# A change to a kernel

A Trainium2 kernel in raw Bass. Each change is traced through the code before it is run; then its result is given, and at the end why.

## The inputs

From the reference program:

~~~python
D_MODEL = 1024
BATCH = 1
SEQ = 512
DEPTH = 1
DA_HEADS = 8
DA_DH = 64
DA_QK = DA_HEADS * 2 * DA_DH
DA_V = DA_HEADS * 2 * DA_DH
DA_QBLOCK = 128
ROPE_THETA = 10000.0
GDN_HEADS = 8
GDN_DK = 128
GDN_DV = 128
GDN_QK = GDN_HEADS * GDN_DK
GDN_VW = GDN_HEADS * GDN_DV
GDN_CONV_DIM = 2 * GDN_QK + GDN_VW
CONV_K = 5
GDN_CHUNK = 64
N_EXPERTS = 16
EXPERT_FF = 2048
CAP_FACTOR = 2
NORM_EPS = 1e-6
IN_WIDTH = 2 * DA_QK + DA_V + GDN_CONV_DIM + GDN_VW + 4 * GDN_HEADS + 2 * D_MODEL
CHUNK = 64
Q_BLOCK = 128
A_HEADS = 4
A_HEAD_DIM = 128
A_WIDTH = A_HEADS * A_HEAD_DIM
A_KV_RANK = 128
IDX_HEADS = 8
IDX_DIM = 64
TOPK_MAX = 256
B_HEADS = 4
B_KEY_DIM = 128
B_VAL_DIM = 128
B_WIDTH = B_HEADS * B_VAL_DIM
B_FORGET = B_HEADS * B_KEY_DIM
D_MIX = A_WIDTH + B_WIDTH
REL_BUCKETS = 32
REL_MAX_DIST = 256
DEEPNORM_ALPHA = (2.0 * DEPTH) ** 0.25
DEEPNORM_BETA = (8.0 * DEPTH) ** -0.25
LN_EPS = 1e-5
RMS_EPS = 1e-6
D_IN_PROJ = int(sum(n for _, n in _SPLITS))
def setup_inputs(seed=0):
    out = dict(first_inputs(seed))
    for name, value in second_inputs(seed + 1).items():
        if name != "x":
            out[name + "_2"] = value
    return out
def setup_inputs(seed=0):
    import zlib
    import numpy as np
    out = dict(_drawn_inputs(seed))
    spreads = {}
    factors = {'gdn_norm_w': 5.323,
     'lambda_q1': 5.717,
     'lambda_k1': 8.0,
     'subln_w': 4.576,
     'norm2_w': 4.173,
     'norm_f_w': 2.734,
     'w_uk_2': 3.175,
     'kv_norm_g_2': 8.0,
     'rel_bias_2': 8.0,
     'lb_logits_2': 4.594,
     'hgrn_norm_g_2': 5.81,
     'ln_b_2': 2.87}
    for name, (base, spread) in spreads.items():
        noise = np.random.default_rng([zlib.crc32(name.encode()), seed]).standard_normal(out[name].shape)
        drawn = base * np.exp(spread * noise) if base else spread * noise
        out[name] = __import__('jax').numpy.asarray(drawn.astype(out[name].dtype))
    for name, factor in factors.items():
        out[name] = (out[name] * factor).astype(out[name].dtype)
    return out
~~~

## The kernel

This version passes the check below. Parts that the changes do not touch are left out, as marked.

~~~python
import math
from contextlib import ExitStack
import numpy as np
import concourse.bass as bass
from concourse import mybir
F32 = mybir.dt.float32
ALU = mybir.AluOpType
ACT = mybir.ActivationFunctionType
AX = mybir.AxisListType.X
P = 128
S = 512
NT = S // P
D = 1024
KD = D // P
HEADS = 8
# ... lines 16 to 21 left out
SLAB = 4096
QA, KA, VA, QKVG, ZG, AB = 0, 1024, 2048, 3072, 6144, 7168
GATE_A, GATE_G = 7200, 8224
A_Q, A_CKV, A_IQ, A_IK, A_IW, A_GATE, B_Q, B_F, B_I, B_GATE = 0, 512, 640, 1152, 1216, 1224, 1736, 2248, 2760, 3272
# ... lines 26 to 31 left out
REL = 640
# ... lines 33 to 72 left out
    def __call__(self, ins, sem=None, last=True):
        sem = self.own if sem is None else sem
# ... lines 75 to 79 left out
def build(nc, io):
    ctx = ExitStack()
    counts = {}
    with ctx:
# ... lines 84 to 86 left out
        def sem(name):
            return cleared.pop(0) if cleared else ctx.enter_context(nc.semaphore(name))
# ... lines 89 to 102 left out
        HT = sb("HT", KD * S)
        SL = [sb(f"SL{i}", SLAB) for i in range(4)]
        R12 = sb("R12", 2 * SLAB)
        R = [None, R12[:, 0:SLAB], R12[:, SLAB:2 * SLAB]] + [sb(f"R{i}", SLAB) for i in range(3, 7)]
# ... lines 107 to 109 left out
        hT = HT[:, :].rearrange("p (k s) -> p k s", k=KD)
# ... lines 111 to 134 left out
        PS = [ctx.enter_context(nc.psum_tensor(f"PS{i}", [P, 512], F32)) for i in range(8)]
        dve_link, act_link, pool_link = sem("dve_link"), sem("act_link"), sem("pool_link")
# ... lines 137 to 148 left out
        def rsqrt(a, out, sums, scale, done, factor=0, eps=0):
            a(nc.scalar.activation(out, sums, ACT.Ln, scale=scale, bias=bias[:, eps:eps + 1]))
            a(nc.scalar.activation(out, out, ACT.Exp, scale=-0.5, bias=bias[:, factor:factor + 1] if factor else 0.0), done)
        slab_in = [sem(f"slab_in{i}") for i in range(8)]
        slab_n = [0] * 8
        SLB = SL + R[1:5]
# ... lines 155 to 160 left out
        def slab(slot, k=KD, cols=512):
            return SLB[slot][:, 0:k * cols].rearrange("p (k n) -> p k n", k=k)
# ... lines 163 to 167 left out
        proj_done, proj_evac, raw_turned, rope_done = sem("proj_done"), sem("proj_evac"), sem("raw_turned"), sem("rope_done")
# ... lines 169 to 183 left out
        H2, K2 = S // 2, KD // 2
        LO, HI, KLO, KHI = slice(0, H2), slice(H2, S), slice(0, K2), slice(K2, KD)
        SEVEN = 7
        M1, M6, M2, M7, M5, M4, M3 = range(SEVEN)
        OPENS = (M1, M6, M5)
        def quarter(reg, i):
            return reg[:, i * K2 * H2:(i + 1) * K2 * H2].rearrange("p (k n) -> p k n", k=K2)
        def left_of(src, s1, s2, s3, s4):
            return {M1: src[:, KLO, LO], M2: src[:, KHI, LO], M3: s4, M4: src[:, KHI, HI], M5: s1, M6: s2, M7: s3}
        def right_of(w, t1_, t2_):
            return {M1: w[:, KLO, LO], M2: w[:, KHI, LO], M3: w[:, KHI, HI], M4: w[:, KLO, LO], M5: t1_, M6: t2_, M7: w[:, KLO, HI]}
        def bank2(ap):
            return ap.rearrange("p (g n) -> p g n", g=2)
# ... lines 197 to 199 left out
        one_, sixth, seventh = bank2(R[6][:, 512:1024]), bank2(R[5][:, 1024:1536]), bank2(R[5][:, 1536:2048])
# ... lines 201 to 298 left out
                def product(i, p):
                    slot = (i + 1) % 4
                    x_, w = left1[p], right_of(slab(slot), T1_, T2_)[p]
                    bank_ = PS[2 * (i % 2) + p % 2]
                    if p == M1:
                        pe.wait_ge(slab_in[slot], 16 * ((i + 1) // 4 + 1))
                        if i >= 2:
                            pe.wait_ge(st_dve, 5 * (i - 1))
                        else:
                            pe.wait_ge(proj_evac, NT)
                    elif p == M6:
                        pe.wait_ge(st_sum, 2)
                        pe.wait_ge(st_t, 4 * i + 2)
                    elif p == M2:
                        pe.wait_ge(st_act, 2 * i + 1)
                    elif p == M7:
                        pe.wait_ge(st_sum, 3)
                        pe.wait_ge(st_t, 4 * i + 3)
                        pe.wait_ge(st_dve, 5 * i + 1)
                    elif p == M5:
                        pe.wait_ge(st_act, 2 * i + 2)
                    elif p == M4:
                        pe.wait_ge(st_t, 4 * i + 4)
                        pe.wait_ge(st_dve, 5 * i + 2)
                    else:
                        pe.wait_ge(st_sum, 4)
                        pe.wait_ge(st_dve, 5 * i + 3)
                    for g in range(2):
                        cols = slice(g * P, (g + 1) * P)
                        for k in range(K2):
                            lhs, rhs = (w[:, k, cols], x_[:, k, :]) if i < NST - 1 else (x_[:, k, cols], w[:, k, :])
                            m = pe.matmul(bank2(bank_[:, :])[:, g, :], lhs, rhs, start=(p in OPENS and g == k == 0), stop=(k == K2 - 1), skip_group_check=True)
                    m.then_inc(st_done, 1)
# ... lines 332 to 624 left out
        p3_done, conv_done, silu_done, sq3, ss3, rstd3, qk_norm, tr3, tr3_evac = [
            sem(n) for n in ("p3_done", "conv_done", "silu_done", "sq3", "ss3", "rstd3", "qk_norm", "tr3", "tr3_evac")]
# ... lines 627 to 855 left out
        with nc.Block() as block:
# ... lines 857 to 874 left out
            def _(pe):
                def rows(n):
                    for q, d, c, heads, B, W in each(n):
                        if n:
                            pe.wait_ge(E4["XL_ready"], q - 1)
                        for i, h in enumerate(heads):
                            col = c * 16 + d * 8 + h
# ... lines 882 to 1136 left out
            def _(dve):
# ... lines 1138 to 1158 left out
                def states(n, d_):
                    for q, d, c, heads, B, W in each(n):
# ... lines 1161 to 1163 left out
                        for i, h in enumerate(heads):
                            col = c * 16 + d * 8 + h
# ... lines 1166 to 1256 left out
            def dest5(i, row, col):
                dst = sg[:, 4 * i:4 * i + 4, :] if i < 2 else gate_pr
# ... lines 1259 to 1295 left out
            PROJ2 = [("b_f", B_F), ("b_q", B_Q), ("a_iq", A_IQ), ("b_i", B_I), ("a_q", A_Q), ("a_gate", A_GATE), ("b_gate", B_GATE)]
# ... lines 1297 to 1308 left out
            after2 = {}
# ... lines 1310 to 1372 left out
            def _(pool):
                g = G_()
                sub = nc.gpsimd.tensor_tensor
                for i in (2, 3):
                    slot, (sm, val) = w5[i]
                    w = slab(slot)
                    t1_, t2_ = wsum5[i]
# ... lines 1380 to 1393 left out
            def _(pe):
# ... lines 1395 to 1399 left out
                def product(i, p):
                    slot, (sm, val) = w5[i]
                    x_, w = left5[i // 2][p], right_of(slab(slot), *wsum5[i])[p]
                    aside = i == 0 and p == M2
                    bank_ = bank2(PS[2 if aside else 2 * (i % 2) + p % 2][:, :])
                    sums_, wsum, wsums_ = 4 * (i // 2), (q_wt, q_t)[i // 2], 4 * (i % 2)
                    if p == M1:
                        pe.wait_ge(sm, val)
                        if i == 0:
                            pe.wait_ge(E4["ex_out"], len(EXTRA) - 2)
                            pe.wait_ge(E4["ex_dve"], len(EXTRA) - 2 - KD)
                        if i == 1:
                            pe.wait_ge(q_dve, dve5(0, "11"))
                        if i >= 2:
                            pe.wait_ge(q_dve, dve5(i - 2, "12"))
                            pe.wait_ge(E4["og_ready"], HEADS)
                    elif p == M6:
                        pe.wait_ge(q_sum, sums_ + 2)
                        pe.wait_ge(wsum, wsums_ + 2)
                    elif p == M2:
                        if not aside:
                            pe.wait_ge(q_act, act5(i, "one"))
                    elif p == M7:
                        pe.wait_ge(q_sum, sums_ + 3)
                        pe.wait_ge(wsum, wsums_ + 3)
                        pe.wait_ge(q_dve, dve5(i, "sixth"))
                    elif p == M5:
                        if i == 0:
                            pe.wait_ge(q_act, act5(i, "one"))
                        elif i == 1:
                            pe.wait_ge(q_act, act5(i, "11"))
                        else:
                            pe.wait_ge(q_dve, dve5(i, "11"))
                    elif p == M4:
                        pe.wait_ge(wsum, wsums_ + 4)
                        pe.wait_ge(q_dve, dve5(i, "seventh"))
                    else:
                        pe.wait_ge(q_sum, sums_ + 4)
                        pe.wait_ge(q_dve, dve5(i, "22"))
                    for g in range(2):
                        for k in range(K2):
                            m = pe.matmul(bank_[:, g, :], w[:, k, g * P:(g + 1) * P], x_[:, k, :], start=((aside or p in OPENS) and g == k == 0),
                                          stop=(k == K2 - 1), skip_group_check=True)
                    m.then_inc(q_done, 1)
# ... lines 1444 to 1523 left out
                def wide(banks, x, part):
                    toks = slice(x % 2 * CAP, (x % 2 + 1) * CAP)
                    for j in range(4):
# ... lines 1527 to 1530 left out
                        for k in range(2):
                            first, last = j == 0 and k == 0, j == 3 and k == 1
# ... lines 1533 to 1548 left out
                def down(x, n):
# ... lines 1550 to 1560 left out
                    for k in range(4):
                        hk = HTE[:, c0 + k, half * CAP:(half + 1) * CAP]
                        first, last = n == 0 and k == 0, n == 3 and k == 3
# ... lines 1564 to 1605 left out
            def _(act):
# ... lines 1607 to 1614 left out
                def first(i):
                    act.wait_ge(q_done, done5(i, M1))
                    if i == NQ - 1:
                        act.wait_ge(merge5, 3)
                    a(nc.scalar.activation(dest5(i, 1, 0), bank2(PS[2 * (i % 2)][:, :]), ACT.Copy), q_act)
                def corner(i):
                    act.wait_ge(q_done, done5(i, M2))
                    a(nc.scalar.activation(dest5(i, 0, 0), bank2(PS[2 * (i % 2)][:, :]), ACT.Copy), q_act)
# ... lines 1623 to 1660 left out
                for x in range(NE):
                    for j in range(2):
                        act.wait_ge(E7["used"], PER * x + 4)
                        nc.scalar.activation(SG[j], GB[j][:, :], ACT.Silu).then_inc(E7["silu"], 1)
# ... lines 1665 to 1672 left out
            def _(dve):
# ... lines 1674 to 1676 left out
                def token_sum(n, k):
                    s1, s2, s3, s4 = sum5[n]
                    a11, a12, a21, a22 = ((hT[:, KLO, LO], hT[:, KHI, LO], hT[:, KLO, HI], hT[:, KHI, HI]),
                                          (ogT[:, KLO, HI], ogT[:, KHI, HI], ogT[:, KLO, LO], ogT[:, KHI, LO]))[n]
                    out, l, r, op = ((s1, a21, a22, ALU.add), (s2, s1, a11, ALU.subtract), (s3, a11, a21, ALU.subtract),
                                     (s4, a12, s2, ALU.subtract))[k]
                    v(tt(out, l, r, op), q_sum)
                def weight_sum(i, k):
                    slot, (sm, val) = w5[i]
                    w = slab(slot)
                    t1_, t2_ = wsum5[i]
                    if k == 0:
                        dve.wait_ge(sm, val)
                    if k == 3:
                        dve.wait_ge(q_done, done5(i, M1))
                    out, l, r = ((t1_, w[:, KLO, HI], w[:, KLO, LO]), (t2_, w[:, KHI, HI], t1_),
                                 (w[:, KLO, HI], w[:, KHI, HI], w[:, KLO, HI]), (w[:, KLO, LO], w[:, KHI, LO], t2_))[k]
                    v(tt(out, l, r, ALU.subtract), q_wt)
# ... lines 1695 to 1701 left out
                def evict(i, what):
                    a_, b_ = [bank2(PS[2 * (i % 2) + n][:, :]) for n in range(2)]
                    one = dest5(i, 1, 0)
                    p, to, bank_, plus = {"11": (M2, dest5(i, 0, 0), bank2(PS[2][:, :]), one), "sixth": (M6, dest5(i, 0, 1), b_, one), "seventh": (M7, dest5(i, 1, 1), b_, one),
                                          "22": (M5, dest5(i, 1, 1), a_, dest5(i, 1, 1)), "21": (M4, one, b_, one),
                                          "12": (M3, dest5(i, 0, 1), a_, dest5(i, 0, 1))}[what]
                    dve.wait_ge(q_done, done5(i, p))
                    if what == EVICT5[i][0]:
                        dve.wait_ge(q_act, act5(i, "one"))
                    v(tt(to, bank_, plus, ALU.add), q_dve)
                def merge(i, row, col):
                    units = slice(4 * (i - 2) + 2 * col, 4 * (i - 2) + 2 * col + 2)
                    gate, to, pr = sg[:, units, tokens5(i, row)], mT[:, units, tokens5(i, row)], dest5(i, row, col)
                    if (row, col) == (0, 0):
                        dve.wait_ge(gate5, i - 1)
                        dve.wait_ge(q_done, done5(i, M2))
# ... lines 1718 to 1759 left out
                dve.wait_ge(q_done, done5(1, M4))
# ... lines 1761 to 1817 left out
                for q in range(NPAIR):
# ... lines 1819 to 1821 left out
                    for e in range(2):
                        x = 2 * q + e
                        for j in range(2):
                            dve.wait_ge(E7["used"], PER * x + 8)
# ... lines 1826 to 1829 left out
                        dve.wait_ge(E7["used"], PER * x + 12)
# ... lines 1831 to 1843 left out
            E8 = {n: sem("f_" + n) for n in ("o_done", "add", "rstd", "x", "t_done", "t_evac", "high", "misc", "free")}
            def r4(ap):
                return ap.rearrange("p (h s) -> p h s", h=4)
            c16 = lambda ap: ap.rearrange("p (a t) -> p a t", a=16)
            aqT, qlT = r4(R[1][:, 0:2048]), r4(R[1][:, 2048:4096])
            iqT, ikz = r4(R[2][:, 0:2048]), (R[2][:, 2048:2560], R[2][:, 2560:3072])
# ... lines 1850 to 1859 stand in the diff
            E9 = {n: sem("g_" + n) for n in names}
            UNITS = []
# ... lines 1862 to 1867 stand in the diff
            score = [R[6][:, 1536 + i * 512:2048 + i * 512] for i in range(3)]
            rel2 = [R[6][:, 3072 + i * 512:3584 + i * 512] for i in range(2)]
# ... lines 1870 to 1874 left out
            E10 = {n: sem("i_" + n) for n in ("dot", "relu", "used", "f", "fr", "out", "in")}
            ITEMS = [(t, h) for t in range(1, NT) for h in range(8)]
            FB = [SL[2][:, 0:2048], SL[2][:, 2048:4096]]
# ... lines 1878 to 1885 left out
            E12 = {n: sem("k_" + n) for n in ("diff", "reset", "F", "Q", "K", "s", "sc", "e", "qe", "kd", "t", "te", "o", "oe", "u", "S", "sq", "ss", "rs", "n", "el")}
# ... lines 1887 to 1890 left out
            wo_in = [sem(f"wo_in{n}") for n in range(2)]
            BIAS0, LEVEL0, TURN, SCAN0, C_TURN, SUMS = 1, 8, 17, 18, 21, 22
# ... lines 1893 to 1896 left out
            def misc(b):
                return PS[6 + b][:, 0:2 * MISC].rearrange("p (t n) -> p t n", t=2)
            junk = R[5][:, 0:D]
            DOTS = {12: 3, 13: 3, 14: 2, 16: 4, 17: 4, 18: 2, 19: 2, 20: 2, 21: 2}
            def dots_after(n):
                first = sum(c for u, c in DOTS.items() if u < n)
                return range(first, first + DOTS.get(n, 0))
# ... lines 1904 to 1906 left out
            def _(sp):
                sp.wait_ge(*clean[0])
                for i in range(2):
# ... lines 1910 to 1922 stand in the diff
                            sp.dma_start(bias_m[:, h, :], skew).then_inc(E10["in"], 16)
# ... lines 1924 to 1930 stand in the diff
            def _(pool):
                g = G_()
                pool.wait_ge(E7["used"], NE * PER)
                g(nc.gpsimd.memset(ikz[0][64:128, :], 0.0), E9["ikpad"])
                g(nc.gpsimd.memset(ikz[1][0:64, :], 0.0), E9["ikpad"])
# ... lines 1936 to 1948 left out
            def _(pe):
                def last_pair(t):
                    if t == 3:
                        pe.wait_ge(E8["add"], 2)
                    for half in range(2):
                        pe.matmul(pair(t)[half][:, :], STc[:, t, :], YP[:, half * 512:(half + 1) * 512], start=True, stop=True)\
                          .then_inc(E8["o_done"], 1)
                def turn_tile(t):
                    pe.wait_ge(E8["x"], t + 1)
                    if t == 3:
                        pe.wait_ge(E8["t_evac"], 1)
                    for k in range(KD):
                        m = pe.transpose(pair(t + 1)[k // 4][:, k % 4 * P:(k % 4 + 1) * P], x3[:, t, k * P:(k + 1) * P], ident)
                        if k % 4 == 3:
                            m.then_inc(E8["t_done"], 1)
                def latent(t):
                    if t == 0:
                        pe.wait_ge(consts_in, 128)
                    pe.wait_ge(E8["t_evac"], t + 1)
                    if t == 3:
                        pe.wait_ge(E8["high"], 1)
# ... lines 1970 to 1972 left out
                    m.then_inc(E8["misc"], 1)
# ... lines 1974 to 1986 left out
                def turn_ik():
                    pe.wait_ge(E8["free"], 2)
                    for t in range(NT):
                        m = pe.transpose(PS[2][0:64, t * P:(t + 1) * P], iktok[:, t, :], ident)
                    m.then_inc(E9["ikt"], 1)
                def index_dot(n):
                    t, h = ITEMS[n]
# ... lines 1994 to 2000 stand in the diff
                    pe.matmul(PS[6 + n % 2][:, 0:W], iqT[:, h // 2, t * P:(t + 1) * P], ikz[h % 2][:, 0:W],
                              start=True, stop=True).then_inc(E10["dot"], 1)
                def bias_row(h):
                    if h:
                        pe.wait_ge(E10["fr"], h)
                    else:
                        pe.wait_ge(E8["free"], 2)
                    pe.matmul(PS[6][:, :], rb[:, h:h + 1].to_broadcast([32, P]), onehot[:, 0:512], start=True, stop=True)
                    pe.matmul(PS[7][:, 0:REL - 512], rb[:, h:h + 1].to_broadcast([32, P]), onehot[:, 512:REL],
# ... lines 2010 to 2016 stand in the diff
                            if a_ % 4 == 3:
                                m.then_inc(E12["s"], 1)
# ... lines 2019 to 2029 left out
                    for a_ in range(16):
                        bank_ = PS[(2 if i % 2 else 4) + a_ // 8]
# ... lines 2032 to 2044 left out
                def scan(c):
                    if c == 0:
# ... lines 2047 to 2053 stand in the diff
                        pe.wait_ge(E12["oe"], c - 1)
                    for h in range(4):
                        a_ = 4 * h + c
# ... lines 2057 to 2065 left out
                def sums(h):
                    pe.wait_ge(E12["sq"], h + 1)
                    if h == 2:
                        pe.wait_ge(E10["relu"], len(ITEMS))
                    pe.matmul(SUM_BANK[h][:, :], ones, sq12[h], start=True, stop=True).then_inc(E12["ss"], 1)
                def c_turn():
                    pe.wait_ge(E9["c"], 4)
                    pe.wait_ge(E12["S"], NT - 1)
                    for t in range(NT):
                        m = pe.transpose(PS[4][:, t * P:(t + 1) * P], ctok[:, t, :], ident)
# ... lines 2076 to 2101 stand in the diff
                        bias_row(n - BIAS0)
                    if LEVEL0 <= n <= LEVEL0 + NL:
                        level(n - LEVEL0)
# ... lines 2105 to 2111 left out
                        q_lat(n - QLAT0)
                    if n == SUMS:
                        for h in range(4):
# ... lines 2115 to 2120 stand in the diff
                def tile(t):
                    act.wait_ge(E8["add"], 2 * t + 2)
                    a(nc.scalar.activation(junk, x3[:, t, :], ACT.Square, accum_out=stat[:, t:t + 1]))
                    rsqrt(a, stat[:, 8 + t:9 + t], stat[:, t:t + 1], 1.0 / D, E8["rstd"])
                def take_tile(t):
                    for hf in range(2 if t < 3 else 1):
                        act.wait_ge(E8["t_done"], 2 * t + hf + 1)
                        a(nc.scalar.activation(hT[:, 4 * hf:4 * hf + 4, t * P:(t + 1) * P],
                                               pair(t + 1)[hf][:, :].rearrange("p (k s) -> p k s", k=4), ACT.Copy),
# ... lines 2130 to 2138 left out
                for b in range(2):
                    act.wait_ge(E8["misc"], 2 * b + 2)
                    a(nc.scalar.activation(iktok[:, 2 * b:2 * b + 2, :], misc(b)[:, :, P:P + 64], ACT.Copy))
                    a(nc.scalar.activation(iw[:, 16 * b:16 * b + 16].rearrange("p (t n) -> p t n", t=2), misc(b)[:, :, P + 64:MISC],
                                           ACT.Copy, scale=8 ** -0.5))
                    a(nc.scalar.activation(ctok[:, 2 * b:2 * b + 2, :], misc(b)[:, :, 0:P], ACT.Copy), E8["free"])
                act.wait_ge(E9["lbd"], 1)
                a(nc.scalar.activation(lbt[:, 0:8], lbt[:, 0:8], ACT.Exp), E9["lbe"])
                act.wait_ge(E9["ikpad"], 2)
                cp = nc.scalar.activation
                def factors(i):
                    act.wait_ge(E12["diff"], i)
                    a(cp(FB[i % 2], FB[i % 2], ACT.Exp), E12["F"])
# ... lines 2152 to 2198 stand in the diff
                        a(cp(eL, c16(bb)[:, :, P - 1], ACT.Exp), E12["el"])
                        act.wait_ge(E12["diff"], NL + 1)
                        a(cp(FB[1], FB[1], ACT.Exp), E12["e"])
                    if n == TURN:
                        for u in range(4):
                            act.wait_ge(E12["t"], u + 1)
                            a(cp(KDt[:, 4 * u:4 * u + 4, :], PS[4 + u % 2][:, :].rearrange("p (a d) -> p a d", a=4), ACT.Copy), E12["te"])
# ... lines 2206 to 2212 left out
                    for m in dots_after(n):
                        W = (ITEMS[m][0] + 1) * P
                        act.wait_ge(E10["dot"], m + 1)
                        if 2 <= m < 8:
                            act.wait_ge(E10["used"], m - 1)
                        elif m >= 8:
                            act.wait_ge(E10["used"], max(8, m - 3))
# ... lines 2220 to 2232 left out
            def _(dve):
                v = V()
                tt, ts, stt = nc.vector.tensor_tensor, nc.vector.tensor_scalar, nc.vector.scalar_tensor_tensor
                def add_pair(t):
                    for half in range(2):
                        xs = x3[:, t, half * 512:(half + 1) * 512]
                        dve.wait_ge(E8["o_done"], 2 * t + half + 1)
                        v(tt(xs, xs, pair(t)[half][:, :], ALU.add), E8["add"])
                def scale(t):
                    dve.wait_ge(E8["rstd"], t + 1)
                    v(stt(x3[:, t, :], x3[:, t, :], stat[:, 8 + t:9 + t], nfrow, ALU.mult, ALU.mult), E8["x"])
# ... lines 2244 to 2247 left out
                scale(0)
                add_pair(2)
                scale(1)
# ... lines 2251 to 2276 stand in the diff
                    mid = b_[:, :, s_ - 1:s_].to_broadcast([P, 1024 // s_, s_])
                    v(tt(f_[:, :, s_:2 * s_], b_[:, :, s_:2 * s_], mid, ALU.subtract))
                    v(tt(f_[:, :, 0:s_], mid, b_[:, :, 0:s_], ALU.subtract), E12["diff"])
                def add(i):
                    if i == 0:
                        for u in range(4):
                            dve.wait_ge(E12["s"], u + 1)
                            ps, dst = PS[2 + u][:, :].rearrange("p (a t) -> p a t", a=4), sco[:, 4 * u:4 * u + 4, :]
# ... lines 2285 to 2287 left out
                    if i < NL:
# ... lines 2289 to 2293 left out
                        for b, r in enumerate(BLK):
                            dst = sco[r, :, r].rearrange("p a (n w) -> p a n w", w=2 * s_)[:, :, :, s_:2 * s_]
# ... lines 2296 to 2299 left out
                    for u in range(2):
# ... lines 2301 to 2303 left out
                        dst = sco[:, 8 * u:8 * u + 8, :].rearrange("p a (n w) -> p a n w", w=2 * s_)[:, :, :, s_:2 * s_]
                        v(tt(t_, ps, mask, ALU.mult))
                        v(tt(dst, dst, t_, ALU.add), E12["sc"])
                def weigh(n):
# ... lines 2308 to 2311 left out
                    dve.wait_ge(E10["relu"], n + 1)
# ... lines 2313 to 2316 left out
                def choose(t, r0=0, r1=TOPK // 8):
# ... lines 2318 to 2324 left out
                    if r1 == TOPK // 8:
                        v(ts(keep[:, t, 0:W], sc, -0.5 * (BIG + STRUCK), -BIG, ALU.is_gt, ALU.mult))
                def queries(i):
                    s_ = LEVELS[i - 1]
                    dve.wait_ge(E12["F"], i)
# ... lines 2330 to 2342 stand in the diff
                        for m in dots_after(LEVEL0 + i):
                            weigh(m)
                last = c16(bb)[:, :, P - 1:P].to_broadcast([P, 16, P])
                v(tt(c16(FB[1]), last, c16(bb), ALU.subtract), E12["diff"])
# ... lines 2347 to 2349 left out
                dve.wait_ge(E8["misc"], NT)
# ... lines 2351 to 2363 left out
                        sem_ = E12["S"] if h == 3 else None
# ... lines 2365 to 2369 left out
                for n in range(LEVEL0 + NL + 1, len(UNITS)):
# ... lines 2371 to 2381 left out
                    if n == TURN - 1:
                        choose(1, 10, 16)
# ... lines 2384 to 2390 stand in the diff
        pTc = [SL[3][:, 1536 + i * 512:2048 + i * 512].rearrange("p (c q) -> p c q", c=NT) for i in range(2)]
        olT = [r4(SL[3][:, 2560 + i * 512:3072 + i * 512]) for i in range(2)]
        lgrow, lbrow = R[4][:, 0:D], R[4][:, D:2 * D]
        sqr, fin = R[1][:, 0:D], R[1][:, D:2 * D]
        E11 = {n: sem("j_" + n) for n in ("s", "lm", "exp", "p", "t", "te", "o", "oe", "v", "g")}
        E13 = {n: sem("l_" + n) for n in ("og", "rows", "y", "x", "sum", "nm", "var", "out", "st")}
# ... lines 2397 to 2399 left out
        with nc.Block() as block:
# ... lines 2401 to 2484 left out
            def _(act):
                a = A()
                nc.scalar.preload_act_table_set("natural_log_exp_and_others")
                def evac(n):
# ... lines 2489 to 2532 left out
            def _(dve):
                v = V()
                tt, ts, stt = nc.vector.tensor_tensor, nc.vector.tensor_scalar, nc.vector.scalar_tensor_tensor
# ... lines 2536 to 2555 left out
                def centre(i):
# ... lines 2557 to 2559 left out
                    dve.wait_ge(E13["sum"], 2 * i + 2)
# ... lines 2561 to 2609 left out
~~~

## The check

Each version is built for the chip and then run in the instruction-level simulator with its race detector on. The run must end, and the outputs must be finite and agree with the reference within bounds. A version can fail by a data race, a semaphore race, a deadlock, NaN or inf, wrong values, a read of memory that it has not written, or a refusal by the build. The simulator fills memory that was never written with NaN and refuses most reads of bytes that still belong to an earlier tile.

## Change 1, to the kernel above

~~~diff
--- before.py
+++ after.py
@@ -1850,10 +1850,10 @@
             cT, ctok = R[2][:, 3072:3584], R[2][:, 3584:4096].rearrange("p (t r) -> p t r", t=NT)
             agT, bgT = r4(SL[2][:, 0:2048]), r4(SL[2][:, 2048:4096])
             bq, kk, bb = R[4][:, 0:2048], R[4][:, 2048:4096], R[5][:, 0:2048]
+            FB1_ = SL[2][:, 2048:4096]
             bqT, kkT, OGl, vtok = r4(bq), r4(kk), r4(bb), r4(R[5][:, 2048:4096])
             iw = gl[:, 0:32]
             lb, olb, lbt = stat[:, 12:16], stat[:, 16:20], stat[:, 20:32]
-            sig = [R[6][:, i * 512:(i + 1) * 512] for i in range(2)]
             csq = R[6][:, 1024:1536]
             iktok = R[6][:, 1024:1280].rearrange("p (t n) -> p t n", t=NT)
             names = ("p", "evac", "ikpad", "lbd", "lbe", "lb", "c_rstd", "c", "ct", "ct_evac", "ql", "ql_evac", "f", "ln", "wuv", "ikt", "ik")
@@ -1862,6 +1862,25 @@
             for i, (name, _) in enumerate(PROJ2):
                 UNITS += [(i, name, j) for j in range(4)]
             UNIT = {(name, j): n for n, (_, name, j) in enumerate(UNITS)}
+            NS5 = 3
+            FIRST = 4 * NS5
+            z_sum, z_wt, z_w4, z_done, z_act, z_dve, z_fn = [sem("z_" + n) for n in ("sum", "wt", "w4", "done", "act", "dve", "fn")]
+            zsum = [quarter(R[5], 2), quarter(R[5], 3), quarter(R[3], 0), quarter(R[3], 1)]
+            zw = [[quarter(R[3], 2), quarter(R[3], 3)],
+                  [R[6][:, 1536 + i * 1024:2560 + i * 1024].rearrange("p (k n) -> p k n", k=K2) for i in range(2)]]
+            left2 = left_of(hT, *zsum)
+            zdst = [r4(FB1_), bqT, iqT]
+            EVICT2 = ("sixth", "seventh", "22", "21", "12")
+            def dest2(i, row, col):
+                return zdst[i][:, 2 * col:2 * col + 2, (LO, HI)[row]]
+            def zbank(i, p):
+                return bank2(PS[(i + p) % 2][:, :])
+            def zdone(i, p):
+                return SEVEN * i + p + 1
+            def zdve(i, what):
+                return len(EVICT2) * i + EVICT2.index(what) + 1
+            def after_product(q):
+                return [n for n in range(FIRST) if -(-(n + 1) * SEVEN // 4) - 1 == q]
             w_uv = kk[:, 0:512].rearrange("p (h r) -> p h r", h=4)
             keep, bias_m = r4(R[3][:, 0:2048]), r4(R[3][:, 2048:4096])
             frow = R[1][:, 0:4 * REL].rearrange("p (h u) -> p h u", h=4)
@@ -1910,13 +1929,16 @@
                     free_ring(sp, SL[i])
                     load2(sp, i)
                 for i in range(2, len(PROJ2)):
-                    used = UNIT[PROJ2[i - 2][0], 3] + 1
-                    sp.wait_ge(E9["p"], used)
+                    if i - 2 < NS5:
+                        sp.wait_ge(z_done, SEVEN * (i - 1))
+                    else:
+                        sp.wait_ge(E9["p"], UNIT[PROJ2[i - 2][0], 3] + 1 - FIRST)
                     load2(sp, i)
                     if i == 2:
                         for h in range(4):
                             sp.wait_ge(E10["fr"], h + 1)
                             sp.dma_start(scratch[h].rearrange("(p u) -> p u", p=P), frow[:, h, :]).then_inc(E10["out"], 16)
+                    if i == 4:
                         sp.wait_ge(E10["out"], 64)
                         for h in range(4):
                             skew = scratch[h, P - 1:P - 1 + P * (REL - 1)].rearrange("(p u) -> p u", p=P)[:, 0:512]
@@ -1924,7 +1946,7 @@
                 sp.wait_ge(E12["t"], 4)
                 sp.dma_start(w_uv, io["w_uv_2"][0].rearrange("h r v -> r h v")).then_inc(E9["wuv"], 16)
                 for n in range(2):
-                    sp.wait_ge(E9["p"], UNIT[("a_gate", "b_gate")[n], 3] + 1)
+                    sp.wait_ge(E9["p"], UNIT[("a_gate", "b_gate")[n], 3] + 1 - FIRST)
                     sp.dma_start(wo_half[n], wo2[:, n * 512:(n + 1) * 512].rearrange("(k p) n -> p k n", p=P)).then_inc(wo_in[n], 16)
                 sp.wait_ge(E10["in"], 64)
             @block.gpsimd
@@ -1994,7 +2016,8 @@
                     W = (t + 1) * P
                     if n == 0:
                         pe.wait_ge(E10["fr"], 4)
-                        pe.wait_ge(E9["evac"], UNIT["a_iq", 3] + 1)
+                        pe.wait_ge(z_act, 2 * NS5)
+                        pe.wait_ge(z_dve, zdve(2, "12"))
                         pe.wait_ge(E9["ik"], 1)
                     if n >= 2:
                         pe.wait_ge(E10["relu"], n - 1)
@@ -2010,7 +2033,7 @@
                               start=True, stop=True).then_inc(E10["f"], 1)
                 def level(i):
                     if i == 0:
-                        pe.wait_ge(E9["evac"], UNIT["b_q", 3] + 1)
+                        pe.wait_ge(z_fn, 7)
                         pe.wait_ge(E9["f"], 4)
                         for a_ in range(16):
                             m = pe.matmul(PS[2 + a_ // 4][:, a_ % 4 * P:(a_ % 4 + 1) * P], c16(kk)[:, a_, :], c16(bq)[:, a_, :], start=True, stop=True)
@@ -2047,7 +2070,7 @@
                         pe.wait_ge(E12["te"], 4)
                         pe.wait_ge(E12["qe"], 1)
                         pe.wait_ge(E12["sc"], L_END[NL])
-                        pe.wait_ge(E9["evac"], UNIT["b_i", 3] + 1)
+                        pe.wait_ge(E9["evac"], UNIT["b_i", 3] + 1 - FIRST)
                     else:
                         pe.wait_ge(E12["S"], c)
                     if c >= 2:
@@ -2076,26 +2099,13 @@
                     m.then_inc(E9["ct"], 1)
                 def q_lat(h):
                     if h == 0:
-                        pe.wait_ge(E9["evac"], UNIT["a_q", 3] + 1)
+                        pe.wait_ge(E9["evac"], UNIT["a_q", 3] + 1 - FIRST)
                     elif h == 1:
                         pe.wait_ge(E9["ct_evac"], 1)
                     else:
                         pe.wait_ge(E9["ql_evac"], h - 1)
                     pe.matmul(PS[5 - h % 2][:, :], w_uk[:, h, :], aqT[:, h, :], start=True, stop=True).then_inc(E9["ql"], 1)
-                for n, (i, name, j) in enumerate(UNITS):
-                    pe.wait_ge(slab_in[i % 2], after2[i])
-                    if n >= 2:
-                        pe.wait_ge(E9["evac"], n - 1)
-                    bank_ = PS[n % 2]
-                    if name == "b_i":
-                        for k in range(KD):
-                            m = pe.matmul(bank_[:, :], hT[:, k, j * P:(j + 1) * P], slab(i % 2)[:, k, :],
-                                          start=(k == 0), stop=(k == KD - 1))
-                    else:
-                        for k in range(KD):
-                            m = pe.matmul(bank_[:, :], slab(i % 2)[:, k, j * P:(j + 1) * P], hT[:, k, :],
-                                          start=(k == 0), stop=(k == KD - 1))
-                    m.then_inc(E9["p"], 1)
+                def fillers(n):
                     if n == 0:
                         turn_ik()
                     if BIAS0 <= n < BIAS0 + 4:
@@ -2115,6 +2125,59 @@
                             sums(h)
                     for m in dots_after(n):
                         index_dot(m)
+                def product(i, p):
+                    x_, w = left2[p], right_of(slab(i % 2), *zw[i % 2])[p]
+                    if p == M1:
+                        pe.wait_ge(slab_in[i % 2], after2[i])
+                        if i:
+                            pe.wait_ge(z_dve, zdve(i - 1, "21"))
+                    elif p == M6:
+                        pe.wait_ge(z_sum, 2)
+                        pe.wait_ge(z_wt, 3 * i + 2)
+                        if i:
+                            pe.wait_ge(z_dve, zdve(i - 1, "12"))
+                    elif p == M2:
+                        pe.wait_ge(z_act, 2 * i + 1)
+                    elif p == M7:
+                        pe.wait_ge(z_sum, 3)
+                        pe.wait_ge(z_wt, 3 * i + 3)
+                        pe.wait_ge(z_dve, zdve(i, "sixth"))
+                    elif p == M5:
+                        pe.wait_ge(z_act, 2 * i + 2)
+                    elif p == M4:
+                        pe.wait_ge(z_w4, i + 1)
+                        pe.wait_ge(z_dve, zdve(i, "seventh"))
+                    else:
+                        pe.wait_ge(z_sum, 4)
+                        pe.wait_ge(z_dve, zdve(i, "22"))
+                    for g in range(2):
+                        for k in range(K2):
+                            m = pe.matmul(zbank(i, p)[:, g, :], w[:, k, g * P:(g + 1) * P], x_[:, k, :], start=(p in OPENS and g == k == 0),
+                                          stop=(k == K2 - 1), skip_group_check=True)
+                    m.then_inc(z_done, 1)
+                for i in range(NS5):
+                    for p in range(SEVEN):
+                        product(i, p)
+                        for n in after_product(SEVEN * i + p):
+                            fillers(n)
+                for n in range(FIRST, len(UNITS)):
+                    i, name, j = UNITS[n]
+                    pe.wait_ge(slab_in[i % 2], after2[i])
+                    if n >= FIRST + 2:
+                        pe.wait_ge(E9["evac"], n - 1 - FIRST)
+                    else:
+                        pe.wait_ge(z_dve, zdve(NS5 - 1, ("21", "12")[n - FIRST]))
+                    bank_ = PS[(n + 1) % 2]
+                    if name == "b_i":
+                        for k in range(KD):
+                            m = pe.matmul(bank_[:, :], hT[:, k, j * P:(j + 1) * P], slab(i % 2)[:, k, :],
+                                          start=(k == 0), stop=(k == KD - 1))
+                    else:
+                        for k in range(KD):
+                            m = pe.matmul(bank_[:, :], slab(i % 2)[:, k, j * P:(j + 1) * P], hT[:, k, :],
+                                          start=(k == 0), stop=(k == KD - 1))
+                    m.then_inc(E9["p"], 1)
+                    fillers(n)
             @block.scalar
             def _(act):
                 a = A()
@@ -2152,47 +2215,74 @@
                 def norm(h):
                     act.wait_ge(E12["ss"], h + 1)
                     rsqrt(a, sq12[h], SUM_BANK[h][:, :], 1.0 / P, E12["rs"])
-                for n, (i, name, j) in enumerate(UNITS):
-                    bank_ = PS[n % 2]
-                    act.wait_ge(E9["p"], n + 1)
+                def first(i):
+                    act.wait_ge(z_done, zdone(i, M1))
+                    a(cp(dest2(i, 1, 0), zbank(i, M1), ACT.Copy), z_act)
+                def corner(i):
+                    act.wait_ge(z_done, zdone(i, M2))
+                    if i == 0:
+                        a(cp(dest2(i, 0, 0), zbank(i, M2), ACT.Exp, scale=-1.0), z_act)
+                    else:
+                        a(cp(dest2(i, 0, 0), zbank(i, M2), ACT.Copy), z_act)
+                def curve(i, row, col):
+                    if (row, col) != (0, 0):
+                        act.wait_ge(z_dve, zdve(i, {(1, 1): "22", (1, 0): "21", (0, 1): "12"}[row, col]))
+                    d = dest2(i, row, col)
+                    if i == 0:
+                        a(cp(d, d, ACT.Exp, scale=-1.0), z_fn)
+                    else:
+                        a(cp(d, d, ACT.Silu), z_fn)
+                def bias_out(h):
+                    act.wait_ge(E10["f"], h + 1)
+                    a(cp(frow[:, h, 0:512], PS[6][:, :], ACT.Copy))
+                    a(cp(frow[:, h, 512:REL], PS[7][:, 0:REL - 512], ACT.Copy), E10["fr"])
+                first(0)
+                act.wait_ge(E9["ikt"], 1)
+                a(cp(ikz[0][0:64, :], PS[2][0:64, :], ACT.Copy))
+                a(cp(ikz[1][64:128, :], PS[2][0:64, :], ACT.Copy), E9["ik"])
+                corner(0)
+                bias_out(0)
+                curve(0, 1, 1)
+                bias_out(1)
+                curve(0, 1, 0)
+                bias_out(2)
+                curve(0, 0, 1)
+                first(1)
+                bias_out(3)
+                corner(1)
+                act.wait_ge(E9["f"], 4)
+                a(cp(FB[1], FB[1], ACT.Ln), E9["ln"])
+                nc.scalar.preload_act_table(ACT.Silu)
+                curve(1, 0, 0)
+                curve(1, 1, 1)
+                curve(1, 1, 0)
+                curve(1, 0, 1)
+                nc.scalar.preload_act_table_set("natural_log_exp_and_others")
+                first(2)
+                factors(1)
+                factors(2)
+                corner(2)
+                for n in range(LEVEL0 + 1, FIRST):
+                    factors(n + 2 - LEVEL0)
+                for n in range(FIRST, len(UNITS)):
+                    i, name, j = UNITS[n]
+                    bank_ = PS[(n + 1) % 2]
+                    act.wait_ge(E9["p"], n + 1 - FIRST)
                     if name == "a_q":
                         if j == 0:
                             act.wait_ge(E10["out"], 64)
                         a(cp(aqT[:, j, :], bank_[:, :], ACT.Copy), E9["evac"])
-                    elif name == "a_iq":
-                        a(cp(iqT[:, j, :], bank_[:, :], ACT.Copy), E9["evac"])
                     elif name == "b_i":
                         a(cp(vtok[:, j, :], bank_[:, :], ACT.Copy), E9["evac"])
                         for t in range(NT if j == 0 else 0):
                             a(cp(csq[:, t * P:(t + 1) * P], ctok[:, t, :], ACT.Square, accum_out=stat[:, t:t + 1]))
                         if j == 0:
                             rsqrt(a, stat[:, 4:8], stat[:, 0:4], 1.0 / P, E9["c_rstd"])
-                    elif name == "b_f":
-                        if j >= 2:
-                            act.wait_ge(E9["f"], j - 1)
-                        a(cp(sig[j % 2], bank_[:, :], ACT.Exp, scale=-1.0), E9["evac"])
                     else:
-                        dst = {"a_gate": agT, "b_q": bqT, "b_gate": bgT}[name]
+                        dst = {"a_gate": agT, "b_gate": bgT}[name]
                         if name == "b_gate":
                             act.wait_ge(E12["n"], 4)
                         a(cp(dst[:, j, :], bank_[:, :], ACT.Silu), E9["evac"])
-                    if BIAS0 <= n < BIAS0 + 4:
-                        act.wait_ge(E10["f"], n - BIAS0 + 1)
-                        a(cp(frow[:, n - BIAS0, 0:512], PS[6][:, :], ACT.Copy))
-                        a(cp(frow[:, n - BIAS0, 512:REL], PS[7][:, 0:REL - 512], ACT.Copy), E10["fr"])
-                    if n == 1:
-                        act.wait_ge(E9["ikt"], 1)
-                        a(cp(ikz[0][0:64, :], PS[2][0:64, :], ACT.Copy))
-                        a(cp(ikz[1][64:128, :], PS[2][0:64, :], ACT.Copy), E9["ik"])
-                    if n == UNIT["b_f", 3]:
-                        act.wait_ge(E9["f"], 4)
-                        a(cp(FB[1], FB[1], ACT.Ln), E9["ln"])
-                        nc.scalar.preload_act_table(ACT.Silu)
-                    if n == UNIT["b_q", 3]:
-                        nc.scalar.preload_act_table_set("natural_log_exp_and_others")
-                    if n == LEVEL0 - 1:
-                        factors(1)
-                        factors(2)
                     if n == LEVEL0 + NL:
                         act.wait_ge(E12["s"], L_END[NL - 1])
                         a(cp(FB[0], bb, ACT.Exp), E12["e"])
@@ -2251,26 +2341,85 @@
                 add_pair(3)
                 scale(2)
                 scale(3)
+                def token_sum(k):
+                    s1, s2, s3, s4 = zsum
+                    a11, a12, a21, a22 = hT[:, KLO, LO], hT[:, KHI, LO], hT[:, KLO, HI], hT[:, KHI, HI]
+                    out, l, r, op = ((s1, a21, a22, ALU.add), (s2, s1, a11, ALU.subtract), (s3, a11, a21, ALU.subtract),
+                                     (s4, a12, s2, ALU.subtract))[k]
+                    v(tt(out, l, r, op), z_sum)
+                def weight_sum(i, k):
+                    w = slab(i % 2)
+                    t1_, t2_ = zw[i % 2]
+                    if k == 0:
+                        dve.wait_ge(slab_in[i % 2], after2[i])
+                    if k == 3:
+                        dve.wait_ge(z_done, zdone(i, M1))
+                    out, l, r = ((t1_, w[:, KLO, HI], w[:, KLO, LO]), (t2_, w[:, KHI, HI], t1_),
+                                 (w[:, KLO, HI], w[:, KHI, HI], w[:, KLO, HI]), (w[:, KLO, LO], w[:, KHI, LO], t2_))[k]
+                    v(tt(out, l, r, ALU.subtract), z_w4 if k == 3 else z_wt)
+                def evict(i, what):
+                    one = dest2(i, 1, 0)
+                    p, to, plus = {"sixth": (M6, dest2(i, 0, 1), one), "seventh": (M7, dest2(i, 1, 1), one),
+                                   "22": (M5, dest2(i, 1, 1), dest2(i, 1, 1)), "21": (M4, one, one),
+                                   "12": (M3, dest2(i, 0, 1), dest2(i, 0, 1))}[what]
+                    dve.wait_ge(z_done, zdone(i, p))
+                    if what == "sixth":
+                        dve.wait_ge(z_act, 2 * i + 1)
+                    v(tt(to, zbank(i, p), plus, ALU.add), z_dve)
+                def forget(row, col):
+                    q = dest2(0, row, col)
+                    if (row, col) == (0, 0):
+                        dve.wait_ge(z_act, 2)
+                    else:
+                        dve.wait_ge(z_fn, {(1, 1): 1, (1, 0): 2, (0, 1): 3}[row, col])
+                    v(ts(q, q, 1.0, None, ALU.add))
+                    v(nc.vector.reciprocal(q, q))
+                    for g in range(2):
+                        j = 2 * col + g
+                        v(ts(q[:, g, :], q[:, g, :], olb[:, j:j + 1], lb[:, j:j + 1], ALU.mult, ALU.add))
+                    v(ts(kkT[:, 2 * col:2 * col + 2, (LO, HI)[row]], q, -1.0, 1.0, ALU.mult, ALU.add), E9["f"])
+                for k in range(3):
+                    weight_sum(0, k)
                 dve.wait_ge(E8["t_done"], 8)
                 v(nc.vector.tensor_copy(hT[:, 4:8, 3 * P:4 * P], pair(4)[1][:, :].rearrange("p (k s) -> p k s", k=4)), E8["high"])
+                dve.wait_ge(E8["t_evac"], NT)
+                token_sum(0)
+                token_sum(1)
                 v(tt(lbt[:, 8:12], lbc[:, 0:4], lbc[:, 4:8], ALU.max))
                 v(tt(lbt[:, 0:4], lbc[:, 0:4], lbt[:, 8:12], ALU.subtract))
                 v(tt(lbt[:, 4:8], lbc[:, 4:8], lbt[:, 8:12], ALU.subtract), E9["lbd"])
+                dve.wait_ge(E8["misc"], NT)
+                token_sum(2)
+                token_sum(3)
+                for k in range(3):
+                    weight_sum(1, k)
                 dve.wait_ge(E9["lbe"], 1)
                 v(tt(lbt[:, 8:12], lbt[:, 0:4], lbt[:, 4:8], ALU.add))
                 v(nc.vector.reciprocal(lbt[:, 8:12], lbt[:, 8:12]))
                 v(tt(lb, lbt[:, 0:4], lbt[:, 8:12], ALU.mult))
                 v(ts(olb, lb, -1.0, 1.0, ALU.mult, ALU.add))
-                for j in range(4):
-                    f = FB[1][:, j * 512:(j + 1) * 512]
-                    dve.wait_ge(E9["evac"], UNIT["b_f", j] + 1)
-                    v(ts(sig[j % 2], sig[j % 2], 1.0, None, ALU.add))
-                    v(nc.vector.reciprocal(sig[j % 2], sig[j % 2]))
-                    v(ts(f, sig[j % 2], olb[:, j:j + 1], lb[:, j:j + 1], ALU.mult, ALU.add))
-                    v(ts(kkT[:, j, :], f, -1.0, 1.0, ALU.mult, ALU.add), E9["f"])
+                weight_sum(0, 3)
+                evict(0, "sixth")
+                forget(0, 0)
+                evict(0, "seventh")
+                evict(0, "22")
+                evict(0, "21")
+                forget(1, 1)
+                evict(0, "12")
+                forget(1, 0)
+                evict(1, "sixth")
+                weight_sum(1, 3)
+                forget(0, 1)
+                evict(1, "seventh")
+                evict(1, "22")
                 dve.wait_ge(E9["ln"], 1)
                 dve.wait_ge(E12["reset"], 1)
                 v(nc.vector.tensor_tensor_scan(bb, resets, FB[1], 0.0, ALU.mult, ALU.add))
+                evict(1, "21")
+                weight_sum(2, 0)
+                weight_sum(2, 1)
+                evict(1, "12")
+                weight_sum(2, 2)
                 def diff(i):
                     s_ = LEVELS[i - 1]
                     b_, f_ = blocks(bb, s_), blocks(FB[i % 2], s_)
@@ -2330,13 +2479,23 @@
                     v(tt(QF[i % 2].rearrange("p (n w) -> p n w", w=s_),
                          blocks(bq, s_)[:, :, s_:2 * s_], blocks(FB[i % 2], s_)[:, :, s_:2 * s_], ALU.mult), E12["Q"])
                 diff(1)
+                evict(2, "sixth")
                 diff(2)
                 add(0)
+                weight_sum(2, 3)
                 queries(1)
                 for i in range(1, NL + 1):
                     if i < NL:
                         queries(i + 1)
+                    if i == 1:
+                        evict(2, "seventh")
+                    elif i == 2:
+                        evict(2, "21")
+                    elif i == 3:
+                        evict(2, "12")
                     add(i)
+                    if i == 1:
+                        evict(2, "22")
                     if i + 2 <= NL:
                         diff(i + 2)
                     if i < NL:
@@ -2384,7 +2543,7 @@
                     if n == SUMS:
                         choose(3, 5, 16)
                 for h in range(3):
-                    dve.wait_ge(E9["evac"], UNIT["b_gate", h] + 1)
+                    dve.wait_ge(E9["evac"], UNIT["b_gate", h] + 1 - FIRST)
                     v(tt(OGl[:, h, :], OGl[:, h, :], bgT[:, h, :], ALU.mult))
         oT = r4(R[6][:, 0:2048])
         lgt = [SL[3][:, i * 512:(i + 1) * 512] for i in range(NB)]
~~~

### Trace

1. Hunks in order.
- Adds `FB1_` = SL[2][2048:4096] (the bytes of FB[1]); removes `sig`.
- Adds the seven-product setup for slabs 0..2 (b_f, b_q, a_iq): semaphores z_*, `zsum` in R[5][2048:4096] and R[3][0:2048], `zw[0]` in R[3][2048:4096], `zw[1]` in R[6][1536:3584], destinations FB[1], bqT, iqT, banks PS[(i+p)%2].
- SP: slab reloads wait on z_done; the skew loads into `bias_m` move to i == 4; E9["p"] counts shift by FIRST = 12.
- PE: `index_dot`, `level(0)`, `scan`, `q_lat` get new waits; the unit loop splits into `product`, `fillers` and units 12..27 on PS[(n+1)%2].
- ACT: a hand-written order of first, corner, curve, bias_out, factors for n < 12.
- DVE: token_sum, weight_sum, evict, forget, interleaved with diff, add, queries.

2. Filler positions. `after_product(q)` holds n with ceil(7(n+1)/4)-1 = q. n=0 gives q=1, n=1 q=3, n=2 q=5, n=3 q=6, n=4 q=8, n=7 q=13, n=8 q=15, n=9 q=17, n=10 q=19, n=11 q=20. So bias rows 0..3 follow products 3, 5, 6, 8; level(0..3) follow (2,M6), (2,M7), (2,M4), (2,M3).

3. Counts. z_act: first(i) gives 2i+1, corner(i) 2i+2, matching the PE waits. z_fn: curve(0,1,1), (0,1,0), (0,0,1) give 1, 2, 3 as `forget` expects; the four curve(1,·) give 4..7, so `pe.wait_ge(z_fn, 7)` covers all of bq. z_wt: three per slab in order 0, 1, 2. E9["f"]: four forgets reach 4. SP at i=2,3,4 waits z_done 7, 14, 21, the end of slab i-2's products; weight_sum(i,3) precedes M4 through z_w4, so the DVE's slab accesses are covered too.

4. Can the first slab's queues lock? PE (0,M1) to ACT first(0); (0,M6) needs z_sum 2, z_wt 2, both early on DVE. turn_ik follows and feeds ACT's `E9["ikt"]` wait. (0,M2) needs z_act 1; corner(0) follows. (0,M7) needs "sixth", issued before forget(0,0), which needs z_act 2. bias_row(0) feeds bias_out(0). M5, then "22", curve(0,1,1); M4, bias_row(1) needs fr 1, given. "21", forget(1,1) on z_fn 1; M3, bias_row(2) needs fr 2: bias_out(1) follows curve(0,1,1) and needs f 2, already issued. "12", forget(1,0) on z_fn 2. No cycle.

5. Slabs 1 and 2. (1,M1) waits zdve(0,"21")=4, (1,M6) waits 5; first(1) follows curve(0,0,1), which waits 5. evict(1,"sixth") waits z_done 9 and z_act 3, both reachable. forget(0,1) gives f=4 after "sixth"; the Ln follows corner(1). The scan on DVE waits ln, then "21", weight_sum(2,0) needs slab 2, loaded after z_done 7. (2,M1) waits 9, first(2) follows curve(1,0,1), which waits 10, issued before diff(1). level(0) after (2,M6) has z_fn 7 and f 4; add(0) waits E12["s"] 1..4 from it. factors(1), factors(2) wait diff 1, 2; diff(2) follows evict(2,"sixth"), which needs only first(2). corner(2) then; "seventh" follows queries(2). (2,M5), "22" after add(1), diff(3), factors(3). The same factors-per-level order as before holds; the bodies of level(i>0) and add are left out. The printed waits form no cycle.

6. Banks PS[0], PS[1]. For slab i, M1, M2, M5, M3 share one bank, M6, M7, M4 the other. Each product waits for the reader of the previous one on its bank (z_act 2i+1, "sixth", z_act 2i+2, "seventh", "22"). M1 of slab i+1 takes the bank of (i,M4) and waits "21"; M6 takes that of (i,M3) and waits "12". n=12 uses PS[1] = (2,M4), waits "21"; n=13 uses PS[0], waits "12". `start` only at g == k == 0 of M1, M6, M5: the Trainium skill page "PSUM — Partial Sum Buffer" states that first_mm clears the whole bank's bits, so g=1 overwrites, and M2, M7, M4, M3 accumulate as the algebra needs. Bank use closes.

7. Aliased SBUF, zw[0] and zsum 2, 3 in R[3]. `bias_m` is now loaded after z_done 21 at i == 4; `keep` is written in `choose`, later on DVE than evict(2,"12"). vtok over zsum 0, 1 is written by ACT after E9["p"] 1, after all products. zw[1] against `score` and `rel2`: those are written after `index_dot`, from n=12. These later uses are ordered. What occupied R[3] and R[6][1536:3584] earlier is left out.

8. weight_sum(2,0) rewrites zw[0], read by (0,M5) and (0,M6); DVE has waited z_done far past 7. weight_sum(0,3) rewrites w[KLO,LO] after z_done 1. Does anything else read slab 0? weight_sum(0,2) rewrites w[:, KLO, HI] early; latent's matmuls (lines 1970 to 1972) are left out.

9. First write of FB[1]. Before the change, DVE wrote FB[1] after an evacuation of unit 0. Now first(0) on ACT writes FB1_ after z_done 1. SL[2] was idle by then unless the left-out lines say otherwise; (0,M1) sits after the latent work on PE, as unit 0 did. Same dependence.

10. token_sum moves: zsum[0], zsum[1] in R[5][2048:4096] are written after `E8["t_evac"]` NT; `junk` is R[5][0:1024], disjoint. `take_tile` issues two copies for t<3 and one for t=3; which increment t_evac is on line 2130, left out, but latent waits t+1, so 4 covers ACT's hT writes. The high half is written by DVE itself. token_sum(2), (3) and weight_sum(1,·) wait `E8["misc"]` NT, which points to latent reading R[3] or R[6]. weight_sum(0,1) writes quarter(R[3],3) before any such wait, after add_pair(3) and scale(3).

11. ACT reads iktok? turn_ik reads R[6][1024:1280], below zw[1]'s start at 1536; no overlap. `frow` in R[1] is unchanged. iqT (R[2][0:2048]) is first written by first(2), as late as before. bqT in R[4] by first(1) after z_done 8.

12. level(0) writes PS[2..5]; ACT's reads of PS[2] for ikz precede z_fn 7 on ACT, chained through `a`. bias_row(0) overwrites PS[6], PS[7] after `E8["free"]` 2. index_dot(0) reads iqT after z_act 6 and zdve(2,"12")=15.

13. Algebra. U=M1; C(0,0)=M1+M2; (0,1)=M1+M6+M5+M3; (1,1)=M1+M6+M7+M5; (1,0)=M1+M6+M7+M4, with the same sums as the phase 5 code for hT. "21" overwrites `one` after "sixth" and "seventh" read it on DVE. Head index j = 2·col+g matches olb, lb. Exp for quadrant (0,0) is folded into corner(0); the other three use curve. diff(2) writes FB[0] and diff(1) FB[1] after the scan, unchanged. Each evict has one PSUM input, which is legal.

14. Removed waits. `E9["evac"]` for b_f, b_q, a_iq are replaced in the printed lines; the a_q wait on `E10["out"]` stays. Waits on E9["p"] or E9["evac"] inside left-out lines cannot be seen. Seven semaphores are added; the total cannot be formed.

15. Weighing. The printed lines show no unordered access, no cycle and correct sums. The riskiest new access is DVE's scratch in R[3] against the `bias_m` load, closed by moving it under `if i == 4` after `sp.wait_ge(z_done, 21)`. The residual risk is a race with earlier tenants of R[3], R[5], R[6] in left-out lines. The forecast is a pass.

Verdict before the run: it passes the check (chance of passing: 62 in 100).

### Result

The version passed the check.

## Why change 1 passed

A near version failed with a data race:

~~~text
RaceCondition: Single-core race (core 0)
READ(HT) without proper synchronization with prior op WRITE(HT) which is Activation instruction #685, but this READ is only synchronized with Activation instructions through #684.
Prior Instruction I-14094 : ACT Activation wait:S[ss3]>=5 out=[dt.float32@HT_set+256:[[4096, 128], [512, 4], [1, 128]]] in=[dt.float32@PS0_set:[[512, 128], [1, 512]], 0, 1, 0] func=ActivationFunctionType.Copy  update:S[act_link]++1
[cut]
~~~

From that version to this one:

~~~diff
--- before.py
+++ after.py
@@ -2383,4 +2383,5 @@
                 dve.wait_ge(E8["t_done"], 8)
                 v(nc.vector.tensor_copy(hT[:, 4:8, 3 * P:4 * P], pair(4)[1][:, :].rearrange("p (k s) -> p k s", k=4)), E8["high"])
+                dve.wait_ge(E8["t_evac"], NT)
                 token_sum(0)
                 token_sum(1)
~~~

The weakest point was `token_sum`, which makes VectorE a new reader of `hT`. All four tiles of `hT` are written by ScalarE's Copy in `take_tile`, except the high half of tile 3, which VectorE copies itself.

The wait that was already there, `dve.wait_ge(E8["t_done"], 8)`, counts PE transposes only. It sufficed before because VectorE merely read PSUM and wrote its own half.

The added `dve.wait_ge(E8["t_evac"], NT)` orders the sums behind ScalarE's copies. Without it the near version raced.

The message shows the prior write I-14094 at `HT_set+256`, pattern `[512, 4], [1, 128]`. That is `hT[:, 0:4, 256:384]`: tile 2, low half, read from PS0. The printed message does not name the reader. It is likely `token_sum(0)`, whose `a21 = hT[:, KLO, HI]` covers tokens 256 to 511. VectorE was ordered only through Activation #684, likely `tile(3)`'s rsqrt via `E8["rstd"]` in `scale(3)`; the copy is #685.

The rule comes from the message, and from the Trainium skill page "Trainium Architecture — The Big Picture": engines synchronize only through semaphores. The line that increments `t_evac` is left out. The pass shows only that the simulator found the count 4 sufficient. No chip run is shown.

The trace in hindsight. The forecast was right. Step 10 decided it by naming the `E8["t_evac"]` wait before `token_sum`, though the incrementing line was left out and the count was inferred from `latent`. Step 15 ranked `bias_m` as riskiest, not this read.

False steps:
- Step 5, evict(2,"sixth") "needs only first(2)": it also waits `z_done` 16, the product (2,M6). That wait closes no cycle.
- Step 11, `iqT` first written "as late as before": `first(2)` now stands before `factors(1)` and `factors(2)` on ScalarE, whereas the old copy of unit 8 came after them.

Steps 5, 7, 8, 9, 10 and 14 rested on left-out lines. The pass settles, for the simulator, the earlier tenants of R[3], R[5], R[6], the unseen waits and the semaphore total.

To carry over. When a change makes a new engine read a buffer that another engine fills from PSUM, check that its waits synchronize it with that engine through the last of the evacuating copies it reads (here `E8["t_evac"]` at its full count); a wait on the producer of the PSUM data does not cover them.
